# A change to a kernel

A Trainium2 kernel in Tile for eight cores. Each change is traced through the code before it is run; then its result is given, and at the end why.

## The inputs

From the reference program:

~~~python
D_MODEL = 2048
BATCH = 1
SEQ = 256
DEPTH = 1
CHUNK = 64
HEAD_DIM = 128
EPS = 1e-6
A_HEADS = D_MODEL // HEAD_DIM
A_LEFT_CHUNKS = 8
A_BAND = (A_LEFT_CHUNKS + 1) * CHUNK
A_MAX_REL = 128
A_WIDTH = A_HEADS * HEAD_DIM
B_HEADS = D_MODEL // (2 * HEAD_DIM)
B_QK_WIDTH = B_HEADS * 2 * HEAD_DIM
B_V_WIDTH = B_HEADS * 2 * HEAD_DIM
Q_BLOCK = 128
C_WIDTH = D_MODEL
C_GROUPS = 16
CONV_K = 3
N_BRANCH = 3
D_FF = 4 * D_MODEL
IN_COLS = 3 * A_WIDTH + 2 * B_QK_WIDTH + B_V_WIDTH + 3 * C_WIDTH
kernel_name = "chunk_causal_hybrid_gated_trunk"
_drawn_inputs = setup_float32
def setup_float32(seed: int = 0) -> dict:
    key = jax.random.key(0)
    ks = jax.random.split(key, 24)
    f32 = jnp.float32
    def nrm(k, shape, scale):
        return jax.random.normal(k, shape, f32) * scale
    D = D_MODEL
    return {
        "x": nrm(ks[0], (BATCH, SEQ, D), 1.0),
        "norm1_g": 1.0 + nrm(ks[1], (DEPTH, D), 0.02),
        "w_in": nrm(ks[2], (DEPTH, D, IN_COLS), D ** -0.5),
        "w_gate": nrm(ks[3], (DEPTH, D, N_BRANCH * D), D ** -0.5),
        "b_gate": nrm(ks[4], (DEPTH, N_BRANCH * D), 0.01),
        "a_qn_g": 1.0 + nrm(ks[5], (DEPTH, HEAD_DIM), 0.02),
        "a_kn_g": 1.0 + nrm(ks[6], (DEPTH, HEAD_DIM), 0.02),
        "a_rel_bias": nrm(ks[7], (DEPTH, A_HEADS, 2 * A_MAX_REL + 1), 0.1),
        "b_qn_g": 1.0 + nrm(ks[8], (DEPTH, HEAD_DIM), 0.02),
        "b_kn_g": 1.0 + nrm(ks[9], (DEPTH, HEAD_DIM), 0.02),
        "b_lq1": nrm(ks[10], (DEPTH, HEAD_DIM), 0.1),
        "b_lk1": nrm(ks[11], (DEPTH, HEAD_DIM), 0.1),
        "b_lq2": nrm(ks[12], (DEPTH, HEAD_DIM), 0.1),
        "b_lk2": nrm(ks[13], (DEPTH, HEAD_DIM), 0.1),
        "b_subln_g": 1.0 + nrm(ks[14], (DEPTH, 2 * HEAD_DIM), 0.02),
        "c_conv_w": nrm(ks[15], (DEPTH, CONV_K, C_WIDTH), CONV_K ** -0.5),
        "w_o": nrm(ks[16], (DEPTH, D, D), D ** -0.5),
        "norm2_g": 1.0 + nrm(ks[17], (DEPTH, D), 0.02),
        "w_mlp1": nrm(ks[18], (DEPTH, D, D_FF), D ** -0.5),
        "w_mlp2": nrm(ks[19], (DEPTH, D_FF, D), D_FF ** -0.5),
    }
def setup_float32(seed=0):
    import zlib
    import numpy as np
    out = dict(_drawn_inputs(seed))
    spreads = {}
    factors = {'b_gate': 8.0,
     'a_qn_g': 8.0,
     'a_kn_g': 8.0,
     'a_rel_bias': 8.0,
     'b_qn_g': 6.439,
     'b_kn_g': 6.013,
     'b_subln_g': 7.569,
     'norm2_g': 3.45}
    for name, (base, spread) in spreads.items():
        noise = np.random.default_rng([zlib.crc32(name.encode()), seed]).standard_normal(out[name].shape)
        drawn = base * np.exp(spread * noise) if base else spread * noise
        out[name] = __import__('jax').numpy.asarray(drawn.astype(out[name].dtype))
    for name, factor in factors.items():
        out[name] = (out[name] * factor).astype(out[name].dtype)
    return out
def setup_inputs():
    return {k: jnp.asarray(v).astype(jnp.bfloat16) for k, v in setup_float32(0).items()}
~~~

## The kernel

This version passes the check below.

~~~python
import concourse.bass as bass
import concourse.tile as tile
from concourse import mybir
BF = mybir.dt.bfloat16
F16 = mybir.dt.float16
F32 = mybir.dt.float32
AF = mybir.ActivationFunctionType
OP = mybir.AluOpType
PE = mybir.EngineType.PE
X = mybir.AxisListType.X
EPS = 1e-6
GROUP = [list(range(8))]
AX = ("core_a", "core_b", "hbm")
def input_shard_spec():
    return {
        "a_rel_bias": (None, AX, None),
        "c_conv_w": (None, None, AX),
        "w_o": (None, None, AX),
        "norm2_g": (None, AX),
        "w_mlp1": (None, None, AX),
        "w_mlp2": (None, None, AX),
    }
def kernel(tc, ins, outs):
    nc = tc.nc
    V, S, G, T, D = nc.vector, nc.scalar, nc.gpsimd, nc.tensor, nc.sync
    out = outs[0]
    x = ins["x"][0]
    w_in = ins["w_in"][0]
    w_gate = ins["w_gate"][0]
    ext = nc.dram_tensor("rel_ext", [2, 384], BF, kind="Internal")
    from contextlib import ExitStack
    with ExitStack() as es:
        E = es.enter_context
        big = E(tc.tile_pool(name="big", bufs=1))
        sb = E(tc.tile_pool(name="sb", bufs=1))
        wk = E(tc.tile_pool(name="wk", bufs=2))
        ps = E(tc.psum_pool(name="ps", bufs=1))
        KB = 1024
        wA = big.tile([128, 16, 4, 256], BF, name="wA", offset=0)
        wB = big.tile([128, 16, 4, 256], BF, name="wB", offset=32 * KB)
        wG = big.tile([128, 2, 16, 256], BF, name="wG", offset=64 * KB)
        wC = big.tile([128, 2, 16, 256], BF, name="wC", offset=80 * KB)
        og = {(h, c): big.tile([128, 8, n], BF, name=f"og{h}{c}", offset=(96 + o) * KB)
              for h, c, n, o in ((0, 0, 256, 0), (1, 0, 128, 4), (1, 128, 128, 6))}
        hg = [[big.tile([128, 8, 4, 128], BF, name=f"hg{h}{j}", offset=(104 + 16 * h + 8 * j) * KB) for j in range(2)]
              for h in range(2)]
        xs = big.tile([128, 2, 1024], BF, name="xs", offset=136 * KB)
        xown = sb.tile([128, 2, 128], BF, name="xown")
        mixg = [sb.tile([128, 8, 2, 128], BF, name=f"mixg{h}") for h in range(2)]
        x1g = [sb.tile([128, 8, 2, 128], BF, name=f"x1g{h}") for h in range(2)]
        statg = sb.tile([128, 8, 2], F32, name="statg")
        statx = sb.tile([128, 8, 2], F32, name="statx")
        ident = sb.tile([128, 128], BF, name="ident")
        identf = sb.tile([128, 128], F32, name="identf")
        onesb = sb.tile([128, 128], BF, name="onesb")
        mask = sb.tile([128, 128], F32, name="mask")
        epsq = sb.tile([128, 1], F32, name="epsq")
        xv = x.rearrange("(h p) c -> p h c", p=128)
        stage = sb.tile([34, 128], BF, name="stage")
        V.memset(onesb[:], 1.0)
        G.memset(ident[:], 1.0)
        G.affine_select(ident[:], ident[:], [[-1, 128]], OP.is_equal, 0.0, base=0, channel_multiplier=1)
        V.memset(epsq[:], 128.0 * EPS)
        mhalf = sb.tile([128, 1], F32, name="mhalf")
        V.memset(mhalf[:], -0.5)
        S.preload_act_table_set("natural_log_exp_and_others")
        pid = nc.partition_id([mybir.EngineType.SP, mybir.EngineType.Pool])
        c0 = pid * 256
        wiv = w_in.rearrange("(k p) (s c) -> p k s c", p=128, s=9)
        wgv = w_gate.rearrange("(k p) (s c) -> p k s c", p=128, s=3)
        mine = bass.ds(c0, 256)
        def load_vx(k):
            D.dma_start(out=wA[:, k, 0:3], in_=wiv[:, k].rearrange("p (t s) c -> p t s c", s=3)[:, :, 2, mine])
        def load_cg(k, n):
            D.dma_start(out=wA[:, k:k + n, 3], in_=wiv[:, k:k + n, 7, mine])
        S.dma_start(out=xs[:, :, 0:256], in_=xv[:, :, 0:256])
        S.dma_start(out=stage[0:16, :], in_=ins["norm1_g"][0].rearrange("(k p) -> k p", p=128))
        S.dma_start(out=xs[:, :, 256:512], in_=xv[:, :, 256:512])
        load_vx(0)
        G.dma_start(out=xown[:], in_=xv[:, :, bass.ds(pid * 128 + 1024, 128)])
        for k in range(1, 16):
            if k == 3:
                D.dma_start(out=xs[:, :, 512:1024], in_=xv[:, :, 512:1024])
            load_vx(k)
            if k == 7:
                load_cg(0, 4)
                load_cg(4, 4)
        load_cg(8, 8)
        for i, s in ((2, 3), (3, 4), (0, 0), (1, 1)):
            for q in range(2):
                D.dma_start(out=wB[:, 8 * q:8 * q + 8, i], in_=wiv[:, 8 * q:8 * q + 8, s, mine])
        for t, i, src, s in ((wC, 1, wiv, 6), (wC, 0, wgv, 2), (wG, 0, wgv, 0), (wG, 1, wgv, 1)):
            for q in range(2):
                D.dma_start(out=t[:, i, 8 * q:8 * q + 8], in_=src[:, 8 * q:8 * q + 8, s, mine])
        def pace(d, after):
            if after is not None:
                tc.add_manual_dep(d.ins, after.ins.name, mybir.DependencyInfo(
                    mybir.DependencyClass.Sync, mybir.DependencyReason.DATA), reason="pace")
        def small_inputs():
            bgv = ins["b_gate"][0].rearrange("(s c) -> s c", s=3)
            G.dma_start(out=stage[16:18, :], in_=ins["norm2_g"][0].rearrange("(k p) -> k p", p=128))
            G.dma_start(out=stage[18:24, :], in_=ins["c_conv_w"][0].rearrange("j (a p) -> (j a) p", p=128))
            G.dma_start(out=stage[24:26, :], in_=bgv[2, mine].rearrange("(a p) -> a p", p=128))
            for i, nm in enumerate(["a_qn_g", "a_kn_g", "b_qn_g", "b_kn_g", "b_lq1", "b_lk1", "b_lq2", "b_lk2"]):
                G.dma_start(out=stage[26 + i:27 + i, :], in_=ins[nm][:, :])
            rb = ins["a_rel_bias"]
            rrow = sb.tile([2, 384], BF, name="rrow")
            G.dma_start(out=rrow[:, 0:257], in_=rb[0])
            bgab = sb.tile([128, 2, 256], BF, name="bgab")
            G.dma_start(out=bgab[:], in_=bgv[0:2, mine].unsqueeze(0).broadcast_to([128, 2, 256]))
            subg = sb.tile([128, 256], BF, name="subg")
            G.dma_start(out=subg[:], in_=ins["b_subln_g"][0:1, :].broadcast_to([128, 256]))
            G.tensor_copy(rrow[:, 257:384], rrow[:, 256:257].to_broadcast([2, 127]))
            G.dma_start(out=ext[:, :], in_=rrow[:])
            hk = sb.tile([128, 2, 2, 128], BF, name="hk")
            for j in range(2):
                G.dma_start(out=hk[:, j], in_=bass.AP(ext, 1 + 128 * j, [[1, 128], [384, 2], [1, 128]]))
            return bgab, subg, hk
        G.tensor_copy(identf[:], ident[:])
        G.memset(mask[:], 0.0)
        G.memset(mask[0:64, 64:128], -1e30)
        xT = big.tile([128, 16, 256], BF, name="xT", offset=152 * KB)
        xg = big.tile([128, 16, 256], BF, name="xg", offset=144 * KB)
        def acc(nm, shape=None, dt=F32):
            return ps.tile(shape or [128, 512], dt, name=nm, tag="acc", bufs=6)
        def trt(nm, shape, dt=BF):
            return ps.tile(shape, dt, name=nm, tag="tr", bufs=2)
        E(tc.manual_schedule(engines={PE}))
        first = ExitStack()
        cc = first.enter_context(tc.collective(
            replica_groups=GROUP,
            shared_outs=[xT[:, 8:16], statx[:]] + [t[:] for t in mixg + x1g + [statg] + hg[0] + hg[1] + list(og.values())],
            sems=13,
        ))
        warm = ps.tile([128, 512], F32, name="warm", tag="acc", bufs=6)
        for i in range(20):
            T.matmul(warm[:, 0:128], onesb[:], onesb[:], start=True, stop=True)
        cols = sb.tile([128, 34], F32, name="cols")
        def g1_cols():
            tg = acc("tg", [128, 16], BF)
            T.transpose(tg[:], stage[0:16, :], ident[0:16, 0:16])
            V.tensor_copy(cols[:, 0:16], tg[:])
        ssq = sb.tile([128, 2, 2], F32, name="ssq")
        sso = sb.tile([128, 2], F32, name="sso")
        def order(a, b):
            tc.add_manual_dep(a.ins, b.ins.name, mybir.DependencyInfo(
                mybir.DependencyClass.NoSync, mybir.DependencyReason.DATA), reason="order")
        def x_piece(k0, n=4):
            tr = trt("xtr", [128, n, 256])
            for kk in range(n):
                for h in range(2):
                    c = (k0 + kk) * 128
                    T.transpose(tr[:, kk, h * 128:h * 128 + 128], xs[:, h, c:c + 128], ident[:])
            if not k0:
                g1_cols()
            for kk in range(n):
                V.tensor_scalar(xg[:, k0 + kk, :], tr[:, kk, :], cols[:, k0 + kk:k0 + kk + 1], None, OP.mult)
            cps.append(S.activation(xT[:, k0:k0 + n], tr[:], AF.Copy))
        cps, own = [], []
        def x_stat(q):
            for h in range(2):
                junk = wk.tile([128, 512], BF, name="junk", bufs=1)
                sq = S.activation(junk[:], xs[:, h, q * 512:q * 512 + 512], AF.Square, accum_out=ssq[:, h, q:q + 1])
                order(sq, own[-1])
        def x_share():
            tr = trt("xtr", [128, 2, 128])
            for h in range(2):
                T.transpose(tr[:, h], xown[:, h], ident[:])
            for h in range(2):
                junk = wk.tile([128, 128], BF, name="junko", bufs=1)
                own.append(S.activation(junk[:], xown[:, h], AF.Square, accum_out=sso[:, h:h + 1]))
                order(own[-1], cps[1])
            xoT = sb.tile([128, 2, 128], BF, name="xoT")
            V.tensor_copy(xoT[:], tr[:])
            sem = cc.sems[12]
            i1 = cc.remote_dma_broadcast_einops(
                xT[:, 8:16], xoT[:].rearrange("p a f -> p (a f)"), remote_sem=sem, repeat="R p f -> S p R f")
            i2 = cc.remote_dma_broadcast_einops(statx[:], sso[:], remote_sem=sem, repeat="R p a -> S p R a")
            res = small_inputs()
            cc.wait_inc(sem, i1 + i2, acquire=[xT[:, 8:16], statx[:]])
            for k in range(8, 16):
                V.tensor_scalar(xg[:, k, :], xT[:, k, :], cols[:, k:k + 1], None, OP.mult)
            return res
        pv = [acc(f"pv{h}", [128, 2, 256]) for h in range(2)]
        pxc = acc("pxc", [128, 2, 256])
        pcg = acc("pcg", [128, 2, 256])
        def cg_half(j):
            for k in range(8 * j, 8 * j + 8):
                for b in range(2):
                    T.matmul(pcg[:, b], wA[:, k, 3, b * 128:b * 128 + 128], xg[:, k, :],
                             start=k == 0 and b == 0, stop=k == 15 and b == 1)
        x_piece(0, 2)
        x_piece(2, 2)
        for i in range(1):
            T.matmul(warm[:, 0:128], onesb[:], onesb[:], start=True, stop=True)
        for k in range(16):
            st, sp = k == 0, k == 15
            for h in range(2):
                T.matmul(pv[h][:], xg[:, k, h * 128:h * 128 + 128], wA[:, k, 0:2], start=st, stop=sp)
            for b in range(2):
                T.matmul(pxc[:, b], wA[:, k, 2, b * 128:b * 128 + 128], xg[:, k, :],
                         start=st and b == 0, stop=sp and b == 1)
            if k == 7:
                cg_half(0)
            if k == 2:
                x_piece(4)
            if k == 3:
                bgab, subg, hk = x_share()
                x_stat(0)
                x_stat(1)
            if k == 10:
                ms = sb.tile([128, 2], F32, name="ms")
                mso = sb.tile([128, 2], F32, name="mso")
                V.reduce_sum(ms[:], ssq[:], axis=X)
                V.reduce_sum(mso[:], statx[:].rearrange("p r h -> p h r"), axis=X)
                V.tensor_tensor(ms[:], ms[:], mso[:], OP.add)
                r1 = sb.tile([128, 2], F32, name="r1")
                V.tensor_scalar(r1[:], ms[:], 1.0 / 2048, EPS, OP.mult, OP.add)
                S.activation(r1[:], r1[:], AF.Ln)
                S.activation(r1[:], r1[:], AF.Exp, scale=-0.5)
                pR = trt("pR", [128, 2, 128], F32)
                dg = big.tile([128, 2, 128], F32, name="dg", offset=136 * KB)
                dgh = big.tile([128, 2, 128], BF, name="dgh", offset=137 * KB)
                dgl = big.tile([128, 2, 128], BF, name="dgl", offset=137 * KB + 512)
                for h in range(2):
                    V.tensor_scalar(dg[:, h], identf[:], r1[:, h:h + 1], None, OP.mult)
                V.tensor_copy(dgh[:], dg[:])
                V.tensor_tensor(dgl[:], dg[:], dgh[:], OP.subtract)
                T.matmul(pR[:], onesb[:], dgh[:], start=True, stop=False)
                T.matmul(pR[:], onesb[:], dgl[:], start=False, stop=True)
                R1 = sb.tile([128, 256], F32, name="R1")
                S.activation(R1[:], pR[:].rearrange("p a b -> p (a b)"), AF.Copy)
                R2 = sb.tile([128, 256], F32, name="R2")
                G.tensor_tensor(R2[:], R1[:], R1[:], OP.mult)
                xh = big.tile([128, 16, 256], F16, name="xh", offset=136 * KB)
                for k2 in range(16):
                    V.scalar_tensor_tensor(xh[:, k2], xT[:, k2], cols[:, k2:k2 + 1], R1[:], OP.mult, OP.mult)
            if k == 12:
                ts = trt("ts", [128, 34])
                T.transpose(ts[:], stage[:, :], ident[0:34, 0:34])
                V.tensor_copy(cols[:, 16:34], ts[:, 16:34])
            if k == 14:
                gqk = sb.tile([128, 4], F32, name="gqk")
                V.tensor_scalar(gqk[:], cols[:, 26:30], 128.0 ** 0.25, None, OP.mult)
                g2h = sb.tile([128, 2], F32, name="g2h")
                V.tensor_scalar(g2h[:], cols[:, 16:18], 0.5, None, OP.mult)
                nbc = sb.tile([128, 2], F32, name="nbc")
                V.tensor_scalar(nbc[:], cols[:, 24:26], 0.5, None, OP.mult)
        cg_half(1)
        lp = sb.tile([128, 2], F32, name="lp")
        lph = sb.tile([128, 2], BF, name="lph")
        lpl = sb.tile([128, 2], BF, name="lpl")
        for i in range(2):
            V.tensor_tensor(lp[:, i:i + 1], cols[:, 30 + 2 * i:31 + 2 * i], cols[:, 31 + 2 * i:32 + 2 * i], OP.mult)
        V.tensor_copy(lph[:], lp[:])
        V.tensor_tensor(lpl[:], lp[:], lph[:], OP.subtract)
        xo = sb.tile([128, 2, 256], BF, name="xo")
        G.tensor_copy(xo[:], xT[:, bass.ds(pid * 2, 2), :])
        wo = big.tile([128, 16, 256], BF, name="wo", offset=152 * KB)
        wov = ins["w_o"][0].rearrange("(k p) c -> p k c", p=128)
        for k in range(0, 16, 8):
            D.dma_start(out=wo[:, k:k + 8], in_=wov[:, k:k + 8])
        xog = sb.tile([128, 2, 256], BF, name="xog")
        for b in range(2):
            G.tensor_scalar(xog[:, b], xo[:, b], cols[:, 16 + b:17 + b], None, OP.mult)
        subg8 = sb.tile([128, 256], F32, name="subg8")
        G.tensor_scalar(subg8[:], subg[:], 0.8, None, OP.mult)
        vt = [sb.tile([128, 2, 256], BF, name=f"vt{h}") for h in range(2)]
        for h in range(2):
            S.activation(vt[h][:], pv[h][:], AF.Copy, scale=r1[:, h:h + 1])
        def bc2(t):
            return t[:].unsqueeze(1).broadcast_to([128, 2, 256])
        u = big.tile([128, 2, 258], F32, name="u", offset=0)
        G.memset(u[:, :, 0:2], 0.0)
        cgs = big.tile([128, 2, 256], F32, name="cgs", offset=3 * KB)
        V.tensor_tensor(cgs[:], pcg[:], bc2(R2), OP.mult)
        V.tensor_tensor(u[:, :, 2:258], cgs[:], pxc[:], OP.mult)
        yc = big.tile([128, 2, 256], F32, name="yc", offset=5 * KB)
        for b in range(2):
            w = lambda j: cols[:, 18 + 2 * j + b:19 + 2 * j + b]
            V.tensor_scalar(yc[:, b], u[:, b, 2:258], w(2), None, OP.mult)
            V.scalar_tensor_tensor(yc[:, b], u[:, b, 1:257], w(1), yc[:, b], OP.mult, OP.add)
            V.scalar_tensor_tensor(yc[:, b], u[:, b, 0:256], w(0), yc[:, b], OP.mult, OP.add)
        HALF = [slice(0, 128), slice(128, 256)]
        FULL = slice(0, 256)
        qkn = [big.tile([128, 2, 256], F16, name=f"qkn{i}", offset=(144 + i) * KB) for i in range(4)]
        pqk, sqs = {}, {}
        def fB(k, sec, b):
            return wB[:, k, sec, b * 128:b * 128 + 128]
        def fC(k, sec, b):
            return wC[:, sec, k, b * 128:b * 128 + 128]
        def chan(pt, w, sec, b, sl, mid={}):
            for k in range(16):
                if k in mid:
                    mid[k]()
                T.matmul(pt[:, b, sl], w(k, sec, b), xh[:, k, sl], start=k == 0, stop=k == 15)
        def qk_proj(i, mid=None):
            pqk[i] = acc(f"pqk{i}", [128, 2, 256])
            chan(pqk[i], fB, i, 0, FULL)
            if mid:
                mid()
            chan(pqk[i], fB, i, 1, FULL)
            sqs[i] = big.tile([128, 512], BF, name=f"sq{i}", offset=(9 + i) * KB)
            S.activation(sqs[i][:], pqk[i][:].rearrange("p a b -> p (a b)"), AF.Square)
        def qk_norm(i):
            ss = trt(f"ss{i}", [128, 512], F32)
            T.matmul(ss[:], onesb[:], sqs[i][:], start=True, stop=True)
            t = (big.tile([128, 2, 256], F32, name=f"qkt{i}", offset=13 * KB) if i % 2
                 else big.tile([128, 2, 256], F32, name=f"qkt{i}", offset=22 * KB))
            S.activation(t[:], ss[:].rearrange("p (a b) -> p a b", a=2), AF.Ln, bias=epsq[:])
            e = S.activation(t[:], t[:], AF.Exp, scale=-0.5)
            if i == 1:
                order(S.preload_act_table_set("exp_and_others"), e)
            V.scalar_tensor_tensor(qkn[i][:], pqk[i][:], gqk[:, i:i + 1], t[:], OP.mult, OP.mult)
        UN = [(0, 1, 0), (0, 1, 1), (2, 3, 0), (2, 3, 1)]
        def scores(o2, un, h):
            iq, ik, b = UN[un]
            q = qkn[iq][:, b, HALF[h]]
            for kb in range(h + 1):
                o = o2[:, kb * 128:kb * 128 + 128]
                T.matmul(o, q, qkn[ik][:, b, HALF[kb]], start=True, stop=True)
        P, PT, an, acts = {}, {}, {}, {}
        ssum = [sb.tile([128, 4], F32, name=f"ssum{h}") for h in range(2)]
        nm = [sb.tile([128, 4], F32, name=f"nm{h}") for h in range(2)]
        def softmax(g, h):
            n = 128 * (h + 1)
            sc = acc(f"sc{g}{h}", [128, 2, n])
            for i in range(2):
                scores(sc[:, i], 2 * g + i, h)
            if g:
                dg = sc[:, :, n - 128:n]
                V.tensor_tensor(dg, dg, mask[:].unsqueeze(1).broadcast_to([128, 2, 128]), OP.add)
            else:
                V.tensor_tensor(sc[:], sc[:], relb[:, :, 256 - n:256], OP.add)
            V.reduce_max(nm[h][:, 2 * g:2 * g + 2], sc[:], axis=X, negate=True)
            for i in range(2):
                un = 2 * g + i
                if g and h:
                    p = big.tile([128, n], F32, name=f"P{h}{un}", offset=(14 + un) * KB)
                else:
                    p = sb.tile([128, n], F32 if g else BF, name=f"P{h}{un}")
                S.activation(p[:], sc[:, i], AF.Exp, bias=nm[h][:, un:un + 1], accum_out=ssum[h][:, un:un + 1])
                P[h, un] = p
            if g:
                c = sb.tile([128, 1], F32, name=f"cB{h}")
                V.reciprocal(c[:], ssum[h][:, 3:4])
                V.scalar_tensor_tensor(c[:], c[:], ssum[h][:, 2:3], nlam[:], OP.mult, OP.mult)
                pb = sb.tile([128, n], BF, name=f"PB{h}")
                V.scalar_tensor_tensor(pb[:], P[h, 3][:], c[:], P[h, 2][:], OP.mult, OP.add)
                P[h, 2] = pb
        def p_trans(g, h):
            n = h + 1
            us = [2] if g else [0, 1]
            t = trt(f"pT{g}{h}", [128, len(us), n, 128])
            for i, un in enumerate(us):
                for kb in range(n):
                    T.transpose(t[:, i, kb], P[h, un][:, kb * 128:kb * 128 + 128], ident[:])
            s = (big.tile([128, len(us), n, 128], BF, name=f"PT{g}{h}", offset=150 * KB + g * KB) if h
                 else sb.tile([128, len(us), n, 128], BF, name=f"PT{g}{h}"))
            V.tensor_copy(s[:], t[:])
            PT[g, h] = s
        def p_v(g):
            o2 = acc(f"o{g}", [128, 2, 256])
            for h in range(2):
                for kb in range(h + 1):
                    if g:
                        T.matmul(o2[:, h], PT[g, h][:, 0, kb], vt[kb][:, 1, :], start=kb == 0, stop=kb == h)
                if g == 0:
                    for i in range(2):
                        for kb in range(h + 1):
                            T.matmul(o2[:, h, i * 128:i * 128 + 128], PT[g, h][:, i, kb],
                                     vt[kb][:, 0, i * 128:i * 128 + 128], start=kb == 0, stop=kb == h)
            rs = [sb.tile([128, 2], F32, name=f"rs{g}{h}") for h in range(2)]
            q = [sb.tile([128, 1], F32, name=f"bq{g}{h}") for h in range(2)]
            for h in range(2):
                an[g, h] = big.tile([128, 256], F32, name=f"an{g}{h}", offset=(18 + 2 * h + g) * KB)
                if g:
                    V.reciprocal(rs[h][:, 0:1], ssum[h][:, 2:3])
                    junk = wk.tile([128, 256], BF, name="junkb")
                    acts[f"sq{h}"] = S.activation(junk[:], o2[:, h], AF.Square, scale=rs[h][:, 0:1], accum_out=q[h][:])
                else:
                    V.reciprocal(rs[h][:], ssum[h][:, 0:2])
            for h in range(2):
                if g:
                    G.tensor_scalar(q[h][:], q[h][:], 1.0 / 256, EPS, OP.mult, OP.add)
                    G.tensor_tensor(q[h][:], q[h][:], mhalf[:], OP.pow)
                    V.tensor_tensor(q[h][:], q[h][:], rs[h][:, 0:1], OP.mult)
                    V.scalar_tensor_tensor(an[g, h][:], o2[:, h], q[h][:], subg8[:], OP.mult, OP.mult)
                else:
                    V.tensor_tensor(an[g, h][:].rearrange("p (i d) -> p i d", i=2),
                                    o2[:, h].rearrange("p (i d) -> p i d", i=2),
                                    rs[h][:].unsqueeze(2).broadcast_to([128, 2, 128]), OP.mult)
        def gate_ab(h, g, mid={}):
            pg = acc(f"pg{h}{g}", [128, 256])
            for k in range(16):
                if k in mid:
                    mid[k]()
                T.matmul(pg[:], xh[:, k, HALF[h]], wG[:, g, k, :], start=k == 0, stop=k == 15)
            z = wk.tile([128, 256], F32, name="gz", bufs=3)
            V.tensor_tensor(z[:], pg[:], bgab[:, g], OP.add)
            S.activation(z[:], z[:], AF.Tanh, scale=0.5)
            return z
        def gated(h, g, z):
            m = (big.tile([128, 256], F32, name=f"m{h}{g}", offset=28 * KB + g * KB) if h
                 else big.tile([128, 256], BF, name=f"m{h}{g}", offset=148 * KB + g * 512))
            V.scalar_tensor_tensor(m[:], z[:], 1.0, an[g, h][:], OP.add, OP.mult)
            return m
        cmix = big.tile([128, 2, 256], F32, name="cmix", offset=7 * KB)
        def c_half(h, pt_bg, pt_gc):
            sl = HALF[h]
            y2 = wk.tile([128, 2, 128], F32, name="y2", bufs=1)
            V.tensor_tensor(y2[:], pt_bg[:, :, sl], yc[:, :, sl], OP.mult)
            z = wk.tile([128, 2, 128], F32, name="gcz", bufs=1)
            for b in range(2):
                order(S.activation(z[:, b], pt_gc[:, b, sl], AF.Tanh, scale=0.5, bias=nbc[:, b:b + 1]), acts["sq1"])
            V.scalar_tensor_tensor(cmix[:, :, sl], z[:], 1.0, y2[:], OP.add, OP.mult)
        paced = {}
        def mix(h, ms_):
            t = trt(f"mT{h}", [128, 2, 128], F32)
            for a in range(2):
                for i, m in enumerate(ms_):
                    T.matmul(t[:, a], m[:, a * 128:a * 128 + 128], ident[:], start=i == 0, stop=i == len(ms_) - 1)
            mt = sb.tile([128, 2, 128], BF, name=f"mixT{h}")
            paced[f"mix{h}"] = V.tensor_tensor(mt[:], t[:], cmix[:, :, HALF[h]], OP.add)
            inc = cc.remote_dma_broadcast_einops(mixg[h][:], mt[:], remote_sem=cc.sems[10 + h], repeat="R p a f -> S p R a f")
            cc.wait_inc(cc.sems[10 + h], inc, acquire=[mixg[h][:]])
        x1b = [sb.tile([128, 2, 128], BF, name=f"x1b{h}") for h in range(2)]
        stat = sb.tile([128, 2], F32, name="stat")
        st_sq = {}
        def out_proj(h, cc, sem):
            po = acc(f"po{h}", [128, 2, 128])
            for b in range(2):
                for k in range(16):
                    T.matmul(po[:, b], wo[:, k, b * 128:b * 128 + 128], mixg[h][:, k // 2, k % 2], start=k == 0, stop=k == 15)
            xs1 = sb.tile([128, 2, 128], BF, name=f"x1s{h}")
            for b in range(2):
                paced[f"x1{h}"] = V.scalar_tensor_tensor(
                    xs1[:, b], po[:, b], g2h[:, b:b + 1], xog[:, b, HALF[h]], OP.mult, OP.add)
            inc = cc.remote_dma_broadcast_einops(x1g[h][:], xs1[:], remote_sem=sem, repeat="R p a f -> S p R a f")
            cc.wait_inc(sem, inc, acquire=[x1g[h][:]])
            x1f = wk.tile([128, 2, 128], F32, name="x1f", bufs=1)
            V.scalar_tensor_tensor(x1f[:], po[:], 0.5, xo[:, :, HALF[h]], OP.mult, OP.add)
            sq = sb.tile([128, 2, 128], BF, name=f"x1q{h}")
            S.activation(sq[:], x1f[:], AF.Square)
            S.activation(x1b[h][:], x1f[:], AF.Copy)
            st_sq[h] = sq
        qk_proj(2)
        qk_proj(3, lambda: qk_norm(2))
        pl = trt("pl", [128, 2], F32)
        T.matmul(pl[:], onesb[:], lph[:], start=True, stop=False)
        T.matmul(pl[:], onesb[:], lpl[:], start=False, stop=True)
        le = sb.tile([128, 2], F32, name="le")
        S.activation(le[:], pl[:], AF.Exp)
        nlam = sb.tile([128, 1], F32, name="nlam")
        V.tensor_scalar(nlam[:], le[:, 1:2], le[:, 0:1], 0.2, OP.subtract, OP.subtract)
        qk_proj(0, lambda: qk_norm(3))
        relb = big.tile([128, 2, 256], F32, name="relb", offset=26 * KB)
        def flipped(j):
            h = hk[:, j]
            return bass.AP(h.tensor, h.offset + 127, [list(h.ap[0]), list(h.ap[1]), [-1, 128]])
        G.tensor_copy(relb[:, :, 0:128], flipped(1))
        G.tensor_tensor(relb[:, :, 128:256], flipped(0), mask[:].unsqueeze(1).broadcast_to([128, 2, 128]), OP.add)
        def mid1():
            qk_norm(0)
            softmax(1, 0)
            softmax(1, 1)
        qk_proj(1, mid1)
        w1 = big.tile([128, 16, 1024], BF, name="w1", offset=32 * KB)
        w1v = ins["w_mlp1"][0].rearrange("(k p) c -> p k c", p=128)
        def load_w1(i, after=None):
            k, c = 2 * (i % 8), 512 * (i // 8)
            pace(D.dma_start(out=w1[:, k:k + 2, c:c + 512], in_=w1v[:, k:k + 2, c:c + 512]), after)
        for i in range(9):
            load_w1(i)
        pbg = acc("pbg", [128, 2, 256])
        chan(pbg, fC, 1, 0, HALF[0])
        qk_norm(1)
        chan(pbg, fC, 1, 1, HALF[0])
        def trans_b():
            p_trans(1, 0)
            p_trans(1, 1)
        def soft_a():
            softmax(0, 0)
            softmax(0, 1)
        def trans_a():
            p_trans(0, 0)
            p_trans(0, 1)
        pgc = acc("pgc", [128, 2, 256])
        chan(pgc, fC, 0, 0, HALF[0], {6: trans_b})
        chan(pgc, fC, 0, 1, HALF[0], {4: soft_a})
        za = gate_ab(0, 0, {2: lambda: p_v(1)})
        zb = gate_ab(0, 1, {2: trans_a, 10: lambda: p_v(0)})
        c_half(0, pbg, pgc)
        ma = gated(0, 0, za)
        mb = gated(0, 1, zb)
        za1 = gate_ab(1, 0, {15: lambda: mix(0, [ma, mb])})
        ma1 = gated(1, 0, za1)
        mb1 = gated(1, 1, gate_ab(1, 1))
        chan(pbg, fC, 1, 0, HALF[1])
        out_proj(0, cc, cc.sems[9])
        chan(pbg, fC, 1, 1, HALF[1])
        chan(pgc, fC, 0, 0, HALF[1])
        chan(pgc, fC, 0, 1, HALF[1])
        c_half(1, pbg, pgc)
        msum = big.tile([128, 256], BF, name="msum", offset=151 * KB + 512)
        G.tensor_tensor(msum[:], ma1[:], mb1[:], OP.add)
        mix(1, [msum])
        w2 = [big.tile([128, 8, 4, 256], BF, name=f"w2{j}", offset=(64 + 16 * j) * KB) for j in range(2)]
        w2v = ins["w_mlp2"][0].rearrange("(r j f p) c -> p j r f c", p=128, j=2, f=4)
        def load_w2(i, after):
            pace(D.dma_start(out=w2[i // 8][:, i % 8], in_=w2v[:, i // 8, i % 8]), after)
        for i in range(9, 14):
            load_w1(i, paced["mix0"])
        for i in range(14, 16):
            load_w1(i, paced["x10"])
        load_w2(0, paced["x10"])
        for i in range(1, 6):
            load_w2(i, paced["mix1"])
        hid = [big.tile([128, 8, 128], BF, name=f"hid{h}", offset=2 * h * KB) for h in range(2)]
        def mlp1(h, j, after=None):
            ph = acc(f"ph{h}{j}", [128, 4, 128])
            for f in range(4):
                fb = j * 4 + f
                for k in range(16):
                    T.matmul(ph[:, f], w1[:, k, fb * 128:fb * 128 + 128], x1g[h][:, k // 2, k % 2], start=k == 0, stop=k == 15)
                if after:
                    after(f)
            rl = big.tile([128, 4, 128], F32, name=f"rl{h}{j}", offset=(4 + 2 * j) * KB)
            S.activation(rl[:], ph[:], AF.Relu)
            paced[f"hid{h}{j}"] = V.tensor_tensor(hid[h][:, j * 4:j * 4 + 4], rl[:], rl[:], OP.mult)
        def stats():
            pst = trt("pst", [128, 2], F32)
            for h in range(2):
                for b in range(2):
                    T.matmul(pst[:, h:h + 1], st_sq[h][:, b], onesb[:, 0:1], start=b == 0, stop=b == 1)
            V.tensor_copy(stat[:], pst[:])
            inc = cc.remote_dma_broadcast_einops(statg[:], stat[:], remote_sem=cc.sems[8], repeat="R p a -> S p R a")
            cc.wait_inc(cc.sems[8], inc, acquire=[statg[:]])
        x1t = [big.tile([128, 2, 128], F32, name=f"x1t{h}", offset=(22 + h) * KB) for h in range(2)]
        def x1back(h):
            t = trt(f"x1T{h}", [128, 2, 128])
            for b in range(2):
                T.transpose(t[:, b], x1b[h][:, b], ident[:])
            paced[f"back{h}"] = S.activation(x1t[h][:], t[:], AF.Copy)
        def send_hid(h, j):
            inc = cc.remote_dma_broadcast_einops(
                hg[h][j][:], hid[h][:, j * 4:j * 4 + 4], remote_sem=cc.sems[2 * h + j], repeat="R p a f -> S p R a f")
            cc.wait_inc(cc.sems[2 * h + j], inc, acquire=[hg[h][j][:]])
        mlp1(0, 0, lambda f: out_proj(1, cc, cc.sems[7]) if f == 3 else None)
        for i in range(6, 16):
            load_w2(i, paced["x11"])
        send_hid(0, 0)
        mlp1(0, 1, lambda f: stats() if f == 2 else None)
        send_hid(0, 1)
        mlp1(1, 0)
        send_hid(1, 0)
        def back(f):
            if f == 1:
                x1back(0)
                x1back(1)
        mlp1(1, 1, back)
        send_hid(1, 1)
        r2 = sb.tile([128, 2], F32, name="r2")
        V.reduce_sum(r2[:], statg[:].rearrange("p r h -> p h r"), axis=X)
        V.tensor_scalar(r2[:], r2[:], 1.0 / 2048, EPS, OP.mult, OP.add)
        V.reciprocal(r2[:], r2[:])
        for h, c, n in ((0, 0, 256), (1, 0, 128), (1, 128, 128)):
            po2 = acc(f"po2{h}{c}", [128, n])
            i = 0
            for j in range(2):
                for r in range(8):
                    for f in range(4):
                        T.matmul(po2[:], hg[h][j][:, r, f], w2[j][:, r, f, c:c + n], start=i == 0, stop=i == 63)
                        i += 1
            ot = sb.tile([128, n], BF, name=f"ot{h}{c}")
            V.scalar_tensor_tensor(ot[:], po2[:], r2[:, h:h + 1],
                                   x1t[h][:].rearrange("p a b -> p (a b)")[:, c:c + n], OP.mult, OP.add)
            slot = 4 + h + c // 128
            inc = cc.remote_dma_broadcast_einops(og[h, c][:], ot[:], remote_sem=cc.sems[slot], repeat="R p f -> S p R f")
            cc.wait_inc(cc.sems[slot], inc, acquire=[og[h, c][:]])
            D.dma_start(out=out[0, h * 128:h * 128 + 128, :].rearrange("p (r f) -> p r f", r=8)[:, :, c:c + n],
                        in_=og[h, c][:])
        first.close()
~~~

## The check

Each version is built for the chip and then run in the instruction-level simulator with its race detector on. The run must end, and the outputs must be finite and agree with the reference within bounds. A version can fail by a data race, a semaphore race, a deadlock, NaN or inf, wrong values, a read of memory that it has not written, or a refusal by the build. The simulator fills memory that was never written with NaN and refuses most reads of bytes that still belong to an earlier tile. Tile gives a tile its slot at its first write; tiles of one tag take their slots in the order in which the code first writes them, while other ready work may be reordered; a deadlock over slots is found when the kernel is built.

## Change 1, to the kernel above

~~~diff
--- before.py
+++ after.py
@@ -176,11 +176,24 @@
             i1 = cc.remote_dma_broadcast_einops(
                 xT[:, 8:16], xoT[:].rearrange("p a f -> p (a f)"), remote_sem=sem, repeat="R p f -> S p R f")
             i2 = cc.remote_dma_broadcast_einops(statx[:], sso[:], remote_sem=sem, repeat="R p a -> S p R a")
+            x_stat(0)
+            x_stat(1)
             res = small_inputs()
             cc.wait_inc(sem, i1 + i2, acquire=[xT[:, 8:16], statx[:]])
-            for k in range(8, 16):
+            for k in range(8, 10):
                 V.tensor_scalar(xg[:, k, :], xT[:, k, :], cols[:, k:k + 1], None, OP.mult)
-            return res
+            ms = sb.tile([128, 2], F32, name="ms")
+            mso = sb.tile([128, 2], F32, name="mso")
+            V.reduce_sum(ms[:], ssq[:], axis=X)
+            V.reduce_sum(mso[:], statx[:].rearrange("p r h -> p h r"), axis=X)
+            V.tensor_tensor(ms[:], ms[:], mso[:], OP.add)
+            r1 = sb.tile([128, 2], F32, name="r1")
+            V.tensor_scalar(r1[:], ms[:], 1.0 / 2048, EPS, OP.mult, OP.add)
+            S.activation(r1[:], r1[:], AF.Ln)
+            S.activation(r1[:], r1[:], AF.Exp, scale=-0.5)
+            for k in range(10, 16):
+                V.tensor_scalar(xg[:, k, :], xT[:, k, :], cols[:, k:k + 1], None, OP.mult)
+            return res + (r1,)
         pv = [acc(f"pv{h}", [128, 2, 256]) for h in range(2)]
         pxc = acc("pxc", [128, 2, 256])
         pcg = acc("pcg", [128, 2, 256])
@@ -205,19 +218,8 @@
             if k == 2:
                 x_piece(4)
             if k == 3:
-                bgab, subg, hk = x_share()
-                x_stat(0)
-                x_stat(1)
-            if k == 10:
-                ms = sb.tile([128, 2], F32, name="ms")
-                mso = sb.tile([128, 2], F32, name="mso")
-                V.reduce_sum(ms[:], ssq[:], axis=X)
-                V.reduce_sum(mso[:], statx[:].rearrange("p r h -> p h r"), axis=X)
-                V.tensor_tensor(ms[:], ms[:], mso[:], OP.add)
-                r1 = sb.tile([128, 2], F32, name="r1")
-                V.tensor_scalar(r1[:], ms[:], 1.0 / 2048, EPS, OP.mult, OP.add)
-                S.activation(r1[:], r1[:], AF.Ln)
-                S.activation(r1[:], r1[:], AF.Exp, scale=-0.5)
+                bgab, subg, hk, r1 = x_share()
+            if k == 12:
                 pR = trt("pR", [128, 2, 128], F32)
                 dg = big.tile([128, 2, 128], F32, name="dg", offset=136 * KB)
                 dgh = big.tile([128, 2, 128], BF, name="dgh", offset=137 * KB)
@@ -235,7 +237,7 @@
                 xh = big.tile([128, 16, 256], F16, name="xh", offset=136 * KB)
                 for k2 in range(16):
                     V.scalar_tensor_tensor(xh[:, k2], xT[:, k2], cols[:, k2:k2 + 1], R1[:], OP.mult, OP.mult)
-            if k == 12:
+            if k == 13:
                 ts = trt("ts", [128, 34])
                 T.transpose(ts[:], stage[:, :], ident[0:34, 0:34])
                 V.tensor_copy(cols[:, 16:34], ts[:, 16:34])
~~~

### Trace

1. The diff, hunk by hunk.
 - Hunk 1, inside `x_share`: `x_stat(0)` and `x_stat(1)` now stand between the second broadcast and `small_inputs()`. They touch `xs`, `junk` and `ssq`.
 - Same hunk: the `xg` loop splits into k = 8, 9 and k = 10..15. Between the halves stand the `ms`, `mso` and `r1` lines, which touch `ssq`, `statx` and three small `sb` tiles. The function returns `res + (r1,)`.
 - Hunk 2: the `k == 3` branch unpacks four values. The rest of the old `k == 10` block (`pR`, `dg`, `dgh`, `dgl`, `R1`, `R2`, `xh`) moves to `k == 12`.
 - Hunk 3: `ts`, which fills `cols[:, 16:34]`, moves from `k == 12` to `k == 13`.

2. Names and shapes. `small_inputs` ends with `return bgab, subg, hk`, a tuple of three, so `res + (r1,)` has four and `bgab, subg, hk, r1 = x_share()` unpacks four. `ms`, `mso` and `r1` are assigned inside `x_share` and are local there; `ssq`, `statx`, `cols`, `X` and `EPS` come from outside and exist before the call at k = 3. `ms` and `mso` have no later use outside (`mix` uses `ms_`). The outer `r1` is bound at k = 3 and read at k = 12 (`r1[:, h:h + 1]` for `dg`) and in the `vt` copies after the loop. The tiles are each created once, with old shapes, so space does not grow.

3. Is `ssq` fully written before `V.reduce_sum(ms[:], ssq[:], axis=X)`? `x_stat(q)` runs h = 0, 1 and writes `ssq[:, h, q:q + 1]`. With q = 0 and 1 all four columns are written by Square accumulators, and both calls precede the reduce in the traced code. The read is therefore a tracked dependency from S to V.

4. Does `x_stat` have what it needs at its new place? It calls `order(sq, own[-1])`, and `own` receives two entries in the `for h in range(2)` loop at the top of `x_share`, before the broadcasts. `own` entries are ordered after `cps[1]`, the Copy of `x_piece(2, 2)`, appended before the k loop. The Squares read `xs[:, h, 0:512]` and `xs[:, h, 512:1024]`; columns 512:1024 come from the D load issued at load index 3, long before in trace order. No part of this chain waits on `r1`. `junk` has one slot, and the four Squares on S write it in turn as before.

5. The semaphore. `i1` and `i2` both increment `cc.sems[12]`, and `cc.wait_inc(sem, i1 + i2, acquire=[xT[:, 8:16], statx[:]])` is unchanged. The inserted Squares touch no semaphore of `cc`, nor `xoT` or `sso`, the broadcast sources. `small_inputs` still stands between sends and wait. Does `mso` read `statx` too early? The reduce now follows the `wait_inc` immediately, but that call acquires `statx[:]`, and the read is traced after it. The increments counted remain those of the same two broadcasts, so that closes.

6. Can V stall in a circle? In code order V now meets xg 8, xg 9, the `ms` chain, then xg 10..15. The chain needs the Squares (S), which need the `xs` load and `cps[1]`; `statx` needs the remote sends. The sends need `xoT`, made by V earlier from PE transposes at k = 3, and `sso` from S. PE at k = 10 waits for `xg[:, 10]`, which may sit behind the V part of the chain. Nothing in that chain needs a PE instruction after the k = 3 transposes. On S, Ln and Exp follow V's `tensor_scalar`, and V's later `xg` operations do not read `r1`. A delay is possible, but no cycle forms, on this core or across the eight: each core's send precedes its wait and needs no received data.

7. PE order and PSUM. PE is under `manual_schedule`, so its order is the code's. The `tr` tag has two slots. First writes run: xtr(0), xtr(2), xtr(4), the `x_share` xtr, `pR`, `ts`, then the first later `ss`. The sequence is the same although two moved. `pR` takes the slot of xtr(4), whose readers are V multiplications into `xg` 4..7 and an S Copy; `ts` takes the slot of the `x_share` xtr, read by `V.tensor_copy(xoT...)`. Those readers do not depend on `pR` or `ts`. The first `ss` needs `pR` freed by the S Copy into `R1`. Every release is reachable.

8. Is an open accumulation group disturbed? At k = 12 groups are open in `pv[0]`, `pv[1]`, `pxc` and `pcg`, all of tag `acc`. The Trainium skill's PSUM page states that a first matmul clears written-bits over its own 2 KiB bank only. `pR` is 2 × 128 fp32, 1 KiB, in a `tr` bank, as is `ts`. Its second matmul (`dgl`, start=False) adds to the first, undisturbed. The split of `pcg` between `cg_half(0)` at k = 7 and `cg_half(1)` after the loop stays.

9. Overlaid addresses. `dg` is at 136 KiB (1 KiB), `dgh` at 137 and `dgl` at 137.5, on top of `xs` (136–140). The last `xs` accessors are `x_piece(4)` at k = 2 and the four Squares, now all traced earlier than `dg`. `xh` at 136–144 KiB covers `xs` and the `dg` tiles and is written after `pR` consumed `dgh` and `dgl`. It stops where `xg` begins, 144 KiB, so PE's reads of `xg` at k = 13..15 and in `cg_half(1)` survive. `xT` at 152 KiB is read by `xh` and `xo` before `wo` is loaded there; those reads are traced before that load still.

10. `cols[:, 16:34]`. It is written at k = 13 by the copy from `ts`. First readers are `gqk`, `g2h` and `nbc` at k = 14, then `lp`, `xog` and `yc`, all after. The `xh` loop and `xg` use only columns 0..15, from `g1_cols`. The stage rows 16..33 come from `small_inputs` at k = 3, tracked. Would k = 13 and k = 14 collide? They are successive trips and the read depends on the write.

11. Consumers of the later block. `R2` is read in `cgs` after the loop; `xh` first by `qk_proj(2)`. Both stand after k = 12. `r1` sums the same quantities, with the same Ln and Exp, so values do not move.

12. Weighing. No fault was found; the change moves independent work. The riskiest new access is the early read of `statx` by `mso`, closed by the `wait_inc` that acquires `statx[:]` just above it. Next is `dg` over `xs`, closed because both `x_stat` calls now precede it even earlier. The forecast is a pass.

Verdict before the run: it passes the check (chance of passing: 93 in 100).

### Result

The version passed the check.

## Why change 1 passed

A near version read memory that it had not written, or went out of bounds:

~~~text
concourse.bass_interp.WorkerFailure: Worker process crashed during simulation: 1 (exit code 1), 2 (exit code 1), 3 (exit code 1), 4 (exit code 1), 5 (exit code 1), 6 (exit code 1), 7 (exit code 1), 8 (exit code 1)
Worker 1 raised RuntimeError: Attempt to read data for sbuf tensor ssq_214 (id: 35) accessed memory that's uninitialized
(The other workers' errors are in this exception's `raised`, and on stderr.)
~~~

From that version to this one:

~~~diff
--- before.py
+++ after.py
@@ -177,4 +177,6 @@
                 xT[:, 8:16], xoT[:].rearrange("p a f -> p (a f)"), remote_sem=sem, repeat="R p f -> S p R f")
             i2 = cc.remote_dma_broadcast_einops(statx[:], sso[:], remote_sem=sem, repeat="R p a -> S p R a")
+            x_stat(0)
+            x_stat(1)
             res = small_inputs()
             cc.wait_inc(sem, i1 + i2, acquire=[xT[:, 8:16], statx[:]])
@@ -218,6 +220,4 @@
             if k == 3:
                 bgab, subg, hk, r1 = x_share()
-                x_stat(0)
-                x_stat(1)
             if k == 12:
                 pR = trt("pR", [128, 2, 128], F32)
~~~

The place most likely to break was `V.reduce_sum(ms[:], ssq[:], axis=X)`, which the change moves from trip k = 10 into `x_share`. Tile traces dependencies in the order in which the code runs, so a read gets a wait only on a write traced before it. Here `x_stat(0)` and `x_stat(1)` stand above `small_inputs()`, and their four Squares fill all four columns of `ssq` through `accum_out=ssq[:, h, q:q + 1]` before the reduce is traced.

The near version kept both calls after `bgab, subg, hk, r1 = x_share()`, so the reduce inside `x_share` was traced before any write of `ssq`. Its message names that tile: `ssq_214` "accessed memory that's uninitialized". The two-line move is the whole difference between the versions.

The other input of the sum, `statx`, is safe because `cc.wait_inc(sem, i1 + i2, acquire=[xT[:, 8:16], statx[:]])` precedes its reduce. That call by default holds no engine; it makes this core's later accesses of the acquired buffers wait for the count. The rule about unwritten memory comes from the message and the check's text; the producer order comes from the code.

The trace in hindsight. Step 3 decided it: both `x_stat` calls are traced before the reduce and write all four columns of `ssq`. Step 7 holds: `pR` and `ts` move to later trips but keep their places in the `tr` tag, and the first later `ss` reuses `pR`'s slot as stated. Step 5 is inexact where it says that the reduce follows the `wait_inc` "immediately": the `xg` operations for k = 8 and 9 and the reduce of `ssq` stand between them, but the reduce of `statx` is still traced after the `wait_inc`, so the finding stands. Step 9's "`xT` at 152 KiB is read by `xh` and `xo` before `wo` is loaded there" holds in the code. Step 12 ranked the `statx` read as the riskiest access, while the near version broke on `ssq`; both had been closed. The pass settles the doubt about a circular wait in step 6 for the simulator; no chip run is shown.

To carry over. When a reduction moves into a helper that runs earlier, check that every call writing its input is also traced before it, not left behind at the call site.
